# A change to a kernel

A Trainium2 kernel in Tile for eight cores. Each change is traced through the code before it is run; then its result is given, and at the end why.

## The inputs

From the reference program:

~~~python
D_MODEL = 1024
BATCH = 1
SEQ = 256
DEPTH = 2
CHUNK = 64
D_MIX = D_MODEL
N_SUB = 3
EPS = 1e-6
D_FF = ((8 * D_MODEL // 3 + 127) // 128) * 128
M_HEADS = 4
M_DQK = D_MODEL // 16
M_DV = D_MODEL // 8
M_WIDTH = M_HEADS * M_DV
GATE_CAP = 15.0
CONV_WIDTH = D_MODEL // 4
CONV_K = 3
A_HEADS = 4
A_KV_HEADS = 2
A_GROUP = A_HEADS // A_KV_HEADS
A_DH = D_MODEL // 16
A_WIDTH = A_HEADS * A_DH
WINDOW = 128
WIN_CHUNKS = WINDOW // CHUNK
N_BUCKETS = 32
MAX_DISTANCE = 128
SPLIT_SIZES = (M_HEADS * M_DQK, M_HEADS * M_DQK, M_WIDTH, M_HEADS, M_HEADS, M_WIDTH,
               CONV_WIDTH, CONV_WIDTH, CONV_WIDTH,
               A_HEADS * A_DH, A_KV_HEADS * A_DH, A_KV_HEADS * A_DH)
P_IN = sum(SPLIT_SIZES)
kernel_name = 'hybrid_mlstm_conv_swa_block'
_drawn_inputs = setup_float32
def setup_float32(seed: int = 0) -> dict:
    key = jax.random.key(0)
    ks = jax.random.split(key, 18)
    f32 = jnp.float32
    D = D_MODEL
    def nrm(k, shape, scale):
        return jax.random.normal(k, shape, f32) * scale
    return {
        'x': nrm(ks[0], (BATCH, SEQ, D), 1.0),
        'c': nrm(ks[1], (BATCH, D), 1.0),
        'ada_w': nrm(ks[2], (DEPTH, D, N_SUB * 3 * D), 0.5 * D ** -0.5),
        'ada_b': nrm(ks[3], (DEPTH, N_SUB * 3 * D), 0.01),
        'norm_pre': 1.0 + nrm(ks[4], (DEPTH, N_SUB, D), 0.05),
        'norm_post': 1.0 + nrm(ks[5], (DEPTH, N_SUB, D), 0.05),
        'ffn_w_gate': nrm(ks[6], (DEPTH, 2, D, D_FF), D ** -0.5),
        'ffn_w_up': nrm(ks[7], (DEPTH, 2, D, D_FF), D ** -0.5),
        'ffn_w_down': nrm(ks[8], (DEPTH, 2, D_FF, D), D_FF ** -0.5),
        'w_in': nrm(ks[9], (DEPTH, D, P_IN), D ** -0.5),
        'mlstm_igate_bias': nrm(ks[10], (DEPTH, M_HEADS), 0.1),
        'mlstm_fgate_bias': jnp.linspace(3.0, 6.0, M_HEADS, dtype=f32)[None, :]
                            + nrm(ks[11], (DEPTH, M_HEADS), 0.1),
        'mlstm_head_norm': 1.0 + nrm(ks[12], (DEPTH, M_WIDTH), 0.05),
        'conv_w': nrm(ks[13], (DEPTH, CONV_K, CONV_WIDTH), CONV_K ** -0.5),
        'attn_sinks': nrm(ks[14], (DEPTH, A_HEADS), 0.5),
        'rel_bias_table': nrm(ks[15], (N_BUCKETS, A_HEADS), 0.5),
        'w_out': nrm(ks[16], (DEPTH, D_MIX, D), D_MIX ** -0.5),
    }
def setup_float32(seed=0):
    import zlib
    import numpy as np
    out = dict(_drawn_inputs(seed))
    spreads = {}
    factors = {'mlstm_igate_bias': 64.0, 'attn_sinks': 8.0}
    for name, (base, spread) in spreads.items():
        noise = np.random.default_rng([zlib.crc32(name.encode()), seed]).standard_normal(out[name].shape)
        drawn = base * np.exp(spread * noise) if base else spread * noise
        out[name] = jnp.asarray(drawn.astype(out[name].dtype))
    for name, factor in factors.items():
        out[name] = (out[name] * factor).astype(out[name].dtype)
    return out
def setup_inputs():
    return {k: jnp.asarray(v).astype(jnp.bfloat16) for k, v in setup_float32(0).items()}
~~~

## The kernel

This version passes the check below.

~~~python
import ml_dtypes
import numpy as np
import concourse.bass as bass
from concourse import mybir
BF = mybir.dt.bfloat16
F32 = mybir.dt.float32
I32 = mybir.dt.int32
A = mybir.AluOpType
AF = mybir.ActivationFunctionType
AX = mybir.AxisListType
RG = [list(range(8))]
EPS = 1e-6
NB = 2
T = 128
DFF = 2816
FS = DFF // 8
FBLK = [(0, 128), (128, 128), (256, 96)]
MAGIC = float(0x5F3759DF)
def input_shard_spec():
    c = ("core_a", "core_b", "hbm")
    return {
        "ffn_w_gate": (None, None, None, c),
        "ffn_w_up": (None, None, None, c),
        "ffn_w_down": (None, None, c, None),
        "w_out": (None, c, None),
    }
def _bucket(rel):
    n = np.abs(rel)
    large = 8 + (np.log(np.maximum(n, 1) / 8) / np.log(128 / 8) * 8).astype(np.int32)
    large = np.minimum(large, 15)
    return (rel > 0).astype(np.int32) * 16 + np.where(n < 8, n, large)
def _consts():
    ident = np.eye(128, dtype=np.float32)
    s = np.arange(128)
    tri = np.where(s[:, None] > s[None, :], 1e30, 0.0).astype(np.float32)
    i = np.arange(128)[:, None]
    j = np.arange(256)[None, :]
    kc, qc = j // 64 - 2, i // 64
    amask = np.where((kc == qc) | (kc == qc - 1), 0.0, -1e30).astype(np.float32)
    rel = np.arange(384) - 255
    oh = (np.arange(32)[:, None] == _bucket(rel)[None, :]).astype(np.float32)
    return ident, tri, amask, oh
def kernel(tc, ins, outs):
    nc = tc.nc
    V, S, PE, SP, G = nc.vector, nc.scalar, nc.tensor, nc.sync, nc.gpsimd
    out = outs[0]
    pid = nc.partition_id()
    own = bass.ds(pid * 128, 128)
    from contextlib import ExitStack
    with ExitStack() as es:
        cst = es.enter_context(tc.sbuf_pool(name="cst", bufs=1))
        wk = es.enter_context(tc.sbuf_pool(name="wk", bufs=2))
        psp = es.enter_context(tc.psum_pool(name="psp", bufs=1))
        drp = nc.dram_tensor("bias_scratch", [2, 128, 384], BF)
        ET = mybir.EngineType
        es.enter_context(tc.manual_schedule(engines={ET.PE, ET.Activation, ET.DVE, ET.SP, ET.Pool}))
        def bank(tag, bufs, dt=F32):
            return psp.tile([128, 512 if dt == F32 else 1024], dt, name="ps_" + tag, tag=tag, bufs=bufs)
        def pa():
            return bank("A", 3)
        def pb():
            return bank("B", 2)
        def py_():
            return bank("Y", 2)
        c_id, c_tri, c_am, c_oh = _consts()
        kcst = cst.tile([128, 512], BF, name="kcst")
        ident, trim, am = kcst[:, 0:128], kcst[:, 128:256], kcst[:, 256:512]
        ohb = cst.tile([32, 384], BF, name="ohb")
        ones = cst.tile([128, 128], BF, name="ones")
        o1024 = cst.tile([128, 128], BF, name="o1024")
        o128 = cst.tile([128, 128], BF, name="o128")
        onesf = cst.tile([128, 128], F32, name="onesf")
        kc = cst.tile([128, 2], F32, name="kc")
        S.preload_act_table_set("natural_log_exp_and_others")
        V.memset(kc[:, 0:1], EPS)
        V.memset(kc[:, 1:2], 15.0)
        def after(i, *deps):
            for d in deps:
                tc.add_manual_dep(
                    i.ins, d.ins.name,
                    mybir.DependencyInfo(mybir.DependencyClass.Sync, mybir.DependencyReason.DATA),
                    reason="order",
                )
        chain = []
        def load(out, in_):
            d = SP.dma_start(out=out, in_=in_)
            chain.append(d)
            if len(chain) > 6:
                after(d, chain[-4 if len(chain) < 24 else -3])
        c8 = cst.tile([8, 128], BF, name="c8")
        k_cst = np.concatenate([c_id, c_tri, c_am], axis=1).astype(ml_dtypes.bfloat16)
        xs = cst.tile([32, 1024], BF, name="xs")
        vr0 = cst.tile([96, 128], BF, name="vr0")
        vr1 = cst.tile([72, 128], BF, name="vr1")
        vr2 = cst.tile([72, 128], BF, name="vr2")
        adw = [cst.tile([128, 3, 8, 384], BF, name=f"adw{l}") for l in range(2)]
        def load_ada(l, i):
            src = ins["ada_w"][l].rearrange("(k p) f -> p k f", p=128)
            for hk in range(2):
                k = slice(hk * 4, hk * 4 + 4)
                load(adw[l][:, i, k], src[:, k, bass.ds(pid * 384 + i * 3072, 384)])
        wg, wu, wd = [], [], []
        for s in range(4):
            wg.append(cst.tile([128, 8, FS], BF, name=f"wg{s}"))
            wu.append(cst.tile([128, 8, FS], BF, name=f"wu{s}"))
            wd.append(cst.tile([128, 3, 1024], BF, name=f"wd{s}"))
        def load_ffn(s):
            l, i = divmod(s, 2)
            for hk in range(2):
                for w, n in ((wg, "ffn_w_gate"), (wu, "ffn_w_up")):
                    k = slice(hk * 4, hk * 4 + 4)
                    load(w[s][:, k], ins[n][l, i].rearrange("(k p) f -> p k f", p=128)[:, k])
            load(wd[s][:, 0:2], ins["ffn_w_down"][l, i, 0:256].rearrange("(k p) f -> p k f", p=128))
            load(wd[s][0:96, 2], ins["ffn_w_down"][l, i, 256:352])
        win = [cst.tile([128, 8, 384], BF, name=f"win{l}") for l in range(2)]
        w8 = [cst.tile([128, 8, 8], BF, name=f"w8{l}") for l in range(2)]
        wo = [cst.tile([128, 1024], BF, name=f"wo{l}") for l in range(2)]
        for l in range(2):
            G.memset(win[l][:, :, 192:256], 0.0)
            G.memset(win[l][:, :, 320:384], 0.0)
        def load_win(l):
            src = ins["w_in"][l].rearrange("(k p) f -> p k f", p=128)
            load(w8[l][:], src[:, :, 1024:1032])
            load(wo[l][:], ins["w_out"][l])
            prev = []
            def ld(c0, n, off):
                if c0 == 0:
                    prev[:] = chain[-3:-1]
                d = SP.dma_start(out=win[l][:, :, c0:c0 + n], in_=src[:, :, bass.ds(off, n)])
                after(d, prev[-2])
                prev.append(d)
            with tc.If(pid < 4) as c1:
                ld(0, 64, pid * 64)
                ld(64, 64, pid * 64 + 256)
                ld(128, 128, pid * 128 + 1032)
                ld(256, 128, pid * 128 + 512)
            with c1.Else():
                with tc.If(pid < 6) as c2:
                    ld(0, 128, pid * 128 + (1544 - 512))
                    ld(128, 128, pid * 128 + (1800 - 512))
                    ld(256, 128, pid * 128 + (2056 - 512))
                with c2.Else():
                    ld(0, 128, pid * 128 + (2312 - 768))
                    ld(128, 64, pid * 64 + (2568 - 384))
                    ld(256, 64, pid * 64 + (2696 - 384))
        SP.dma_start(out=c8[:], in_=ins["c"].rearrange("a (k p) -> (a k) p", p=128))
        S.dma_start(out=kcst[:], in_=nc.inline_tensor(k_cst, name="k_cst")[:, :])
        load_ada(0, 0)
        for b in range(NB):
            S.dma_start(out=xs[b * 16:b * 16 + 16], in_=ins["x"][0, bass.ds(pid * 16 + b * 128, 16)])
        S.dma_start(out=vr1[0:72], in_=ins["ada_b"][0].rearrange("(k p) -> k p", p=128))
        S.dma_start(out=vr0[0:48], in_=ins["norm_pre"].rearrange("l s (k p) -> (l s k) p", p=128))
        S.dma_start(out=vr0[48:96], in_=ins["norm_post"].rearrange("l s (k p) -> (l s k) p", p=128))
        gs_b = cst.tile([128, 3, 8], BF, name="gs_b")
        gb = cst.tile([128, 2, 2], F32, name="gb")
        sk = cst.tile([128, 2, 2], F32, name="sk")
        nsk = cst.tile([128, 2, 2], F32, name="nsk")
        tb_ = cst.tile([32, 4], BF, name="tb_")
        h4 = pid % 4
        g2 = pid % 2
        load_ffn(0)
        SP.dma_start(out=tb_[:], in_=ins["rel_bias_table"][:, :])
        SP.dma_start(out=ohb[:], in_=nc.inline_tensor(c_oh.astype(ml_dtypes.bfloat16), name="k_oh")[:, :])
        for j, n in enumerate(("mlstm_igate_bias", "mlstm_fgate_bias", "attn_sinks")):
            SP.dma_start(out=gs_b[:, j], in_=ins[n].rearrange("l h -> (l h)").unsqueeze(0).to_broadcast([128, 8]))
        vr3 = cst.tile([8, 128], BF, name="vr3")
        SP.dma_start(out=vr3[0:2], in_=ins["mlstm_head_norm"][:, bass.ds((pid % 4) * 128, 128)])
        SP.dma_start(out=vr3[2:8], in_=ins["conv_w"].rearrange("l k f -> (l k) f")[:, bass.ds((pid % 2) * 128, 128)])
        def loads1():
            load_ada(0, 1)
            load_win(0)
        def loads2():
            load_ada(0, 2)
            bias_back()
            load_ffn(1)
        def loads3():
            SP.dma_start(out=vr2[:], in_=ins["ada_b"][1].rearrange("(k p) -> k p", p=128))
            load_ada(1, 0)
            load_ffn(2)
            load_ada(1, 1)
            load_win(1)
            load_ada(1, 2)
            load_ffn(3)
        V.memset(ones[:], 1.0)
        V.memset(o1024[:], 1.0 / 1024)
        V.memset(o128[:], 1.0 / 128)
        V.memset(onesf[:], 1.0)
        def sigmoid(o, x, scale=-1.0):
            S.activation(o, x, AF.Exp, scale=scale)
            S.activation(o, o, AF.Ln, bias=1.0)
            S.activation(o, o, AF.Exp, scale=-1.0)
        cT = cst.tile([128, 8], BF, name="cT")
        pt = bank("T", 1, BF)
        PE.transpose(pt[:, 0:8], c8[:], ident[0:8, 0:8])
        cf = wk.tile([128, 2, 8], F32, name="cf")
        V.tensor_scalar(cf[:, 0], pt[:, 0:8], -80.0, None, op0=A.max)
        sigmoid(cf[:, 1], cf[:, 0])
        V.tensor_tensor(cT[:], pt[:, 0:8], cf[:, 1], op=A.mult)
        vc0 = cst.tile([128, 96], F32, name="vc0")
        vc1 = cst.tile([128, 72], F32, name="vc1")
        vc3 = cst.tile([128, 8], F32, name="vc3")
        vc2 = cst.tile([128, 72], F32, name="vc2")
        def vtrans(vc, vr, n):
            p = bank("T", 1, BF)
            PE.transpose(p[:, 0:n], vr[0:n], ident[0:n, 0:n])
            V.tensor_copy(vc[:, 0:n], p[:, 0:n])
        av = cst.tile([128, 6, 8], F32, name="av")
        bv = cst.tile([128, 6, 8], F32, name="bv")
        cv = cst.tile([128, 6, 8], F32, name="cv")
        def exchange(*xs_):
            outs_ = [x[0] for x in xs_]
            with tc.collective(replica_groups=RG, shared_outs=outs_, sems=len(xs_)) as cc:
                incs = []
                for (dst, src, kind), r in zip(xs_, cc.sems):
                    pat = {"repeat": "R p f -> S p R f"} if kind == "ag" else {"rearrange": "R p S f -> S p R f"}
                    incs.append(cc.remote_dma_broadcast_einops(dst, src, remote_sem=r, **pat))
                for (dst, src, kind), r, inc in zip(xs_, cc.sems, incs):
                    cc.wait_inc(r, inc, acquire=[dst])
        msg = {}
        def mods_mm(s):
            l, i = divmod(s, 3)
            pm = bank("T", 1)
            for q in range(3):
                for k in range(8):
                    PE.matmul(pm[:, q:q + 1], lhsT=adw[l][:, i, k, q * 128:q * 128 + 128], rhs=cT[:, k:k + 1], start=k == 0, stop=k == 7)
            ms = wk.tile([128, 3], F32, name="ms")
            V.tensor_copy(ms[:], pm[:, 0:3])
            mg = wk.tile([128, 8, 3], F32, name="mg")
            msg[s] = mg
            return (mg[:], ms[:], "ag")
        def mods_post(s):
            l, i = divmod(s, 3)
            vb = (vc1, vc2)[l]
            mm = wk.tile([128, 8, 3], F32, name="mm")
            V.tensor_tensor(mm[:], msg[s][:], vb[:, 24 * i:24 * i + 24].rearrange("p (r f) -> p r f", f=3), op=A.add)
            m = mm[:].rearrange("p r f -> p (r f)")
            V.scalar_tensor_tensor(av[:, s], m[:, 8:16], 1.0, vc0[:, 8 * s:8 * s + 8], op0=A.add, op1=A.mult)
            V.tensor_copy(bv[:, s], m[:, 0:8])
            V.scalar_tensor_tensor(cv[:, s], m[:, 16:24], 1.0, vc0[:, 48 + 8 * s:56 + 8 * s], op0=A.add, op1=A.mult)
        xT = [cst.tile([128, 8, 16], F32, name=f"xT{b}") for b in range(NB)]
        hsh = [None] * NB
        def bk(v):
            return v.unsqueeze(2).to_broadcast([128, 8, 16])
        def tk(v):
            return v.unsqueeze(1).to_broadcast([128, 8, 16])
        def sqr(src, nm):
            sq = wk.tile([128, 8, 16], BF, name="sq" + nm)
            S.activation(sq[:], src, AF.Square)
            return sq
        def stats(sq, p=None):
            p = bank("Y", 2) if p is None else p
            for k in range(8):
                PE.matmul(p[:, 0:16], lhsT=o1024[:], rhs=sq[:, k], start=k == 0, stop=k == 7)
            return p
        def rsq(p, nm):
            r = wk.tile([128, 16], F32, name="rs" + nm)
            S.activation(r[:], p[:, 0:16], AF.Ln, bias=kc[:, 0:1])
            S.activation(r[:], r[:], AF.Exp, scale=-0.5)
            return r
        def t816(nm, dt=F32):
            return wk.tile([128, 8, 16], dt, name=nm)
        def new_h(b):
            hsh[b] = wk.tile([128, 8, 16], BF, name=f"hsh{b}")
        def apply_h(b, s, xa, r):
            u = t816("hu")
            V.tensor_tensor(u[:], xa[:], tk(r[:]), op=A.mult)
            V.tensor_tensor(hsh[b][:], u[:], bk(bv[:, s]), op=A.add)
        ysrc = [None] * NB
        class Steps:
            def __init__(self, d):
                self.d = d
            def __call__(self, *names):
                for n in names:
                    if n in self.d:
                        self.d[n]()
        ALL = "total sq1 cy st1 ln1 ex1 tt x sq2 xa st2 ln2 ex2 u h".split()
        def P2(b, s, yr):
            st = {}
            def total():
                py = bank("Y", 2)
                for r in range(8):
                    PE.matmul(py[:, 0:128], lhsT=ident, rhs=yr[:, r], start=r == 0, stop=r == 7)
                st["py"] = py[:, 0:128].rearrange("p (k t) -> p k t", k=8)
                st["ps"] = bank("Y", 2)
            def stat():
                st["p"] = stats(st["sq"], st["ps"])
            def ln(nm):
                st["r"] = wk.tile([128, 16], F32, name="rs" + nm)
                S.activation(st["r"][:], st["p"][:, 0:16], AF.Ln, bias=kc[:, 0:1])
            def ex():
                S.activation(st["r"][:], st["r"][:], AF.Exp, scale=-0.5)
            def xa():
                st["xa"] = t816("xa")
                V.tensor_tensor(st["xa"][:], xT[b][:], bk(av[:, s + 1]), op=A.mult)
            def sqa():
                st["sq"] = sqr(st["py"], "a")
            def cy():
                st["cy"] = t816("cy")
                V.tensor_tensor(st["cy"][:], st["py"], bk(cv[:, s]), op=A.mult)
            def sqb():
                st["sq"] = sqr(xT[b][:], "b")
            def hu():
                st["u"] = t816("hu")
                V.tensor_tensor(st["u"][:], st["xa"][:], tk(st["r"][:]), op=A.mult)
            def hb():
                V.tensor_tensor(hsh[b][:], st["u"][:], bk(bv[:, s + 1]), op=A.add)
            def tt():
                st["tt"] = t816("tt")
                V.tensor_tensor(st["tt"][:], st["cy"][:], tk(st["r"][:]), op=A.mult)
            def xadd():
                V.tensor_tensor(xT[b][:], xT[b][:], st["tt"][:], op=A.add)
            d = dict(total=total, sq1=sqa, cy=cy, st1=stat, ln1=lambda: ln("a"), ex1=ex, tt=tt, x=xadd)
            if s < 5:
                d.update(sq2=sqb, xa=xa, st2=stat, ln2=lambda: ln("b"), ex2=ex, u=hu, h=hb)
            return Steps(d)
        def warm(n):
            p = bank("T", 1)
            for _ in range(n):
                PE.matmul(p[:, 0:512], lhsT=ident, rhs=kcst[:], start=True, stop=True)
        def down(b, wt, rhs):
            ys = wk.tile([128, 8, 8, 16], BF, name=f"ys{b}", bufs=1)
            ps = [pb(), pb()]
            for hb in range(2):
                for jj in range(4):
                    fb = hb * 4 + jj
                    PE.matmul(ps[hb][:, jj * 128:jj * 128 + 128], lhsT=wt(fb), rhs=rhs, start=True, stop=True)
                evac(ys, ps, hb)
            ysrc[b] = ys[:].rearrange("p s j i -> p s (j i)")
        def hblk(hT, k):
            return hT[:, :, k * 16:k * 16 + 16]
        def ffn1(b, s, f, hT, z):
            act = wk.tile([128, 3, 128], BF, name="act")
            g01, gu2, u01 = pa(), pa(), pa()
            def mm(o_, w, j):
                o, n = FBLK[j]
                for k in range(8):
                    PE.matmul(o_[0:n], lhsT=w[:, k, o:o + n], rhs=hblk(hT, k), start=k == 0, stop=k == 7)
            gc = wk.tile([128, 384], F32, name="gc")
            sg = wk.tile([128, 384], F32, name="sg")
            c01, c2 = (slice(0, 128), slice(0, 256)), (slice(0, 96), slice(256, 384))
            actf = act[:].rearrange("p j t -> p (j t)")
            def sig(c, i):
                if i == 0:
                    S.activation(sg[c], gc[c], AF.Exp, scale=-1.0)
                elif i == 1:
                    S.activation(sg[c], sg[c], AF.Ln, bias=1.0)
                else:
                    S.activation(sg[c], sg[c], AF.Exp, scale=-1.0)
            mm(g01[:, 0:128], wg[f], 0)
            mm(g01[:, 128:256], wg[f], 1)
            V.tensor_scalar(gc[c01], g01[c01], -80.0, None, op0=A.max)
            z("total", "sq1", "cy")
            mm(gu2[:, 0:128], wg[f], 2)
            sig(c01, 0)
            V.tensor_scalar(gc[c2], gu2[0:96, 0:128], -80.0, None, op0=A.max)
            sig(c01, 1)
            z("st1", "ln1")
            mm(u01[:, 0:128], wu[f], 0)
            sig(c01, 2)
            z("ex1")
            sig(c2, 0)
            V.tensor_tensor(gc[c01], gc[c01], sg[c01], op=A.mult)
            mm(u01[:, 128:256], wu[f], 1)
            sig(c2, 1)
            z("tt")
            sig(c2, 2)
            mm(gu2[:, 128:256], wu[f], 2)
            V.tensor_tensor(actf[c01], gc[c01], u01[c01], op=A.mult)
            z("x", "sq2")
            V.tensor_tensor(gc[c2], gc[c2], sg[c2], op=A.mult)
            z("xa")
            V.tensor_tensor(actf[c2], gc[c2], gu2[0:96, 128:256], op=A.mult)
            ys = wk.tile([128, 8, 8, 16], BF, name=f"ys{b}", bufs=1)
            ps = [pb(), pb()]
            def dn(hb, k):
                n = FBLK[k][1]
                for jj in range(4):
                    fb = hb * 4 + jj
                    PE.matmul(ps[hb][:, jj * 128:jj * 128 + 128], lhsT=wd[f][0:n, k, fb * 128:fb * 128 + 128], rhs=act[0:n, k], start=k == 0 and jj == 0, stop=k == 2, skip_group_check=True)
            dn(0, 0)
            dn(0, 1)
            z("st2", "ln2", "ex2", "u", "h")
            dn(1, 0)
            dn(0, 2)
            evac(ys, ps, 0)
            dn(1, 1)
            dn(1, 2)
            evac(ys, ps, 1)
            ysrc[b] = ys[:].rearrange("p s j i -> p s (j i)")
        def evac(ys, ps, hb):
            for eng, j0, j1 in (((S, 0, 4),), ((V, 0, 2), (S, 2, 4)))[hb]:
                dst = ys[:, :, hb * 4 + j0:hb * 4 + j1, :].rearrange("p s j i -> p j s i")
                src = ps[hb][:, j0 * 128:j1 * 128].rearrange("p (j s i) -> p j s i", j=j1 - j0, s=8)
                (S.copy if eng is S else V.tensor_copy)(dst, src)
        wrep = [cst.tile([128, 2, 8, 128], BF, name=f"wrep{l}") for l in range(2)]
        kT = [cst.tile([64, 256], BF, name=f"kT{l}") for l in range(2)]
        vv = [cst.tile([128, 2, 128], BF, name=f"vv{l}") for l in range(2)]
        Gc = [cst.tile([128, 256], F32, name=f"Gc{l}") for l in range(2)]
        Mx = [cst.tile([128, 256], F32, name=f"Mx{l}") for l in range(2)]
        acol = [cst.tile([128, 2], F32, name=f"acol{l}") for l in range(2)]
        uc = [cst.tile([128, 258], F32, name=f"uc{l}") for l in range(2)]
        akT = [cst.tile([128, 256], BF, name=f"akT{l}") for l in range(2)]
        vz = [cst.tile([128, 2, 192], BF, name=f"vz{l}") for l in range(2)]
        bias = cst.tile([128, 2, 256], F32, name="bias")
        for l in range(2):
            G.memset(uc[l][:, 0:2], 0.0)
            G.memset(vz[l][:], 0.0)
        bbs = []
        def bias_out():
            tb2 = cst.tile([32, 2], BF, name="tb2")
            V.tensor_copy(tb2[:], tb_[:, bass.ds(g2 * 2, 2)])
            for h in range(2):
                p = bank("T", 1)
                PE.matmul(p[:, 0:384], lhsT=tb2[:, h:h + 1].to_broadcast([32, 128]), rhs=ohb[:], start=True, stop=True)
                rb = wk.tile([128, 384], BF, name="rb")
                V.tensor_copy(rb[:], p[:, 0:384])
                SP.dma_start(out=drp[h], in_=rb[:])
        def bias_back():
            for h in range(2):
                bb = wk.tile([128, 256], BF, name="bb")
                SP.dma_start(out=bb[:], in_=bass.AP(drp, h * 128 * 384 + 127, [[383, 128], [1, 256]]))
                bbs.append(bb)
        def mixer_setup():
            for l in range(2):
                V.tensor_copy(gb[:, l, 0:1], gs_b[:, 0, bass.ds(h4 + 4 * l, 1)])
                V.tensor_copy(gb[:, l, 1:2], gs_b[:, 1, bass.ds(h4 + 4 * l, 1)])
                V.tensor_copy(sk[:, l], gs_b[:, 2, bass.ds(g2 * 2 + 4 * l, 2)])
            V.tensor_scalar(nsk[:], sk[:], -1.0, None, op0=A.mult)
            vtrans(vc3, vr3, 8)
        def make_wrep(l):
            for q in range(2):
                G.tensor_copy(wrep[l][:, q], w8[l][:, :, bass.ds(h4 + 4 * q, 1)].to_broadcast([128, 8, 128]))
        def proj(o_, w, hT):
            for k in range(8):
                PE.matmul(o_, lhsT=w[:, k], rhs=hblk(hT, k), start=k == 0, stop=k == 7)
        class Lazy:
            def __init__(self, make):
                self.make, self.t = make, None
            def __getitem__(self, k):
                if self.t is None:
                    self.t = self.make()
                return self.t[k]
        def sb(n, shape=(128, 128), dt=F32, **k):
            return Lazy(lambda: wk.tile(list(shape), dt, name=n, **k))
        def held(t):
            G.memset(t[:, 0:1] if len(t.shape) == 2 else t[:, 0, 0:1], 0.0)
            return t
        def mlstm(b, l, hT, mx):
            tb = slice(b * 128, b * 128 + 128)
            w = win[l]
            tf, ti, ab, jk, mt, fl, gs, da, ng = map(sb, ("tf", "ti", "ab", "jk", "mt", "fl", "gs", "da", "ng"))
            D = sb("D", (128, 2, 128))
            P = sb("P", (128, 2, 128), BF)
            qT = sb("qT", (64, 128), BF)
            vf = sb("vf", dt=BF)
            sn = sb("sn", dt=BF)
            if b == 0:
                fl, gs = (held(wk.tile([128, 128], F32, name=n)) for n in ("fl", "gs"))
                P = held(wk.tile([128, 2, 128], BF, name="P"))
            else:
                tf, ti = (held(wk.tile([128, 128], F32, name=n)) for n in ("tf", "ti"))
            pf, pi_, po, pv, pk = (Lazy(pa) for _ in range(5))
            if b == 0:
                pi_, pk = po, pf
            st = {}
            def act(o, i, f, **k):
                return lambda: S.activation(o[:], i[:], f, **k)
            def qTc():
                V.tensor_copy(qT[:], pv[0:64, 0:128])
            def kTc():
                V.tensor_copy(kT[l][:, tb], pv[64:128, 0:128])
            def scG():
                gi = 0.0 if b == 0 else Gc[l][:, 127:128]
                V.tensor_tensor_scan(Gc[l][:, tb], onesf[:], tf[:], gi, op0=A.mult, op1=A.add)
            def scM():
                mi = -1e30 if b == 0 else Mx[l][:, 127:128]
                V.tensor_tensor_scan(Mx[l][:, tb], onesf[:], ab[:], mi, op0=A.mult, op1=A.max)
            def fpc():
                for j in range(b + 1):
                    PE.matmul(pk[:, 256 + j * 128:256 + j * 128 + 128], lhsT=kT[l][:, j * 128:j * 128 + 128], rhs=qT[:], start=True, stop=True)
            def vtT():
                st["vt"] = bank("T", 1, BF)
                PE.transpose(st["vt"][:, 0:128], vf[:], ident)
            def fD():
                if b == 1:
                    S.activation(D[:, 0], Mx[l][:, tb], AF.Exp, scale=-1.0, bias=acol[l][:, 0:1])
                S.activation(D[:, b], mt[:], AF.Exp, scale=-1.0, bias=acol[l][:, b:b + 1])
            def fP():
                for j in range(b + 1):
                    V.scalar_tensor_tensor(P[:, j], pk[:, 256 + j * 128:256 + j * 128 + 128], 0.125, D[:, j], op0=A.mult, op1=A.mult)
            def pdn():
                st["pq"] = bank("B", 2)
                for c, lt in ((128, lambda j: ones[:]), (0, lambda j: vv[l][:, j])):
                    for j in range(b + 1):
                        PE.matmul(st["pq"][:, c:c + 128], lhsT=lt(j), rhs=P[:, j], start=j == 0, stop=j == b)
            def pq(c):
                return st["pq"][:, c:c + 128]
            return Steps(dict(
                pf=lambda: proj(pf[:, 0:128], wrep[l][:, 1], hT),
                tfc=lambda: V.tensor_scalar(tf[:], pf[:, 0:128], gb[:, l, 1:2], -600.0, op0=A.add, op1=A.max),
                pi=lambda: proj(pi_[:, 0:128], wrep[l][:, 0], hT),
                tic=lambda: V.tensor_scalar(ti[:], pi_[:, 0:128], gb[:, l, 0:1], -600.0, op0=A.add, op1=A.max),
                Ef=act(tf, tf, AF.Exp, scale=-2.0 / 15),
                Lf=act(tf, tf, AF.Ln, bias=1.0),
                Xf=act(tf, tf, AF.Exp, scale=-1.0),
                E2f=act(tf, tf, AF.Exp, scale=-30.0, bias=kc[:, 1:2]),
                L2f=act(tf, tf, AF.Ln, bias=1.0),
                Ei=act(ti, ti, AF.Exp, scale=-2.0 / 15),
                Li=act(ti, ti, AF.Ln, bias=1.0),
                Xi=act(ti, ti, AF.Exp, scale=-1.0),
                qk=lambda: proj(pv[:, 0:128], w[:, :, 0:128], hT),
                v=lambda: proj(po[:, 128:256], w[:, :, 256:384], hT),
                o=lambda: proj(po[:, 256:384], w[:, :, 128:256], hT),
                qTc=qTc, kTc=kTc, G=scG, M=scM,
                ab=lambda: V.scalar_tensor_tensor(ab[:], ti[:], 30.0, Gc[l][:, tb], op0=A.mult, op1=A.add),
                pc=fpc,
                vfc=lambda: S.copy(vf[:], po[:, 128:256]),
                vtT=vtT,
                vvc=lambda: S.copy(vv[l][:, b], st["vt"][:, 0:128]),
                mt=lambda: V.tensor_tensor(mt[:], Mx[l][:, tb], trim, op=A.add),
                jk=lambda: V.scalar_tensor_tensor(jk[:], ab[:], 1.0, ident, op0=A.mult, op1=A.mult, accum_out=acol[l][:, b:b + 1]),
                D=fD,
                fl=lambda: V.tensor_tensor(fl[:], Gc[l][:, tb], Mx[l][:, tb], op=A.subtract),
                flE=act(fl, fl, AF.Exp, bias=kc[:, 1:2]),
                P=fP, pdn=pdn,
                abs=lambda: S.activation(da[:], pq(128), AF.Abs),
                sn=lambda: S.activation(sn[:], pq(0), AF.Square),
                pm=lambda: PE.matmul(pq(256), lhsT=o128[:], rhs=sn[:], start=True, stop=True),
                gs0=lambda: V.tensor_scalar(gs[:], po[:, 256:384], -80.0, None, op0=A.max),
                gs1=act(gs, gs, AF.Exp, scale=-1.0),
                gs2=act(gs, gs, AF.Ln, bias=1.0),
                gs3=act(gs, gs, AF.Exp, scale=-1.0),
                dmax=lambda: V.tensor_tensor(da[:], da[:], fl[:], op=A.max),
                dsq=lambda: V.scalar_tensor_tensor(da[:], da[:], EPS, da[:], op0=A.mult, op1=A.mult),
                add=lambda: V.tensor_tensor(da[:], da[:], pq(256), op=A.add),
                Ln=act(da, da, AF.Ln),
                Exp=act(da, da, AF.Exp, scale=-0.5),
                ng=lambda: V.scalar_tensor_tensor(ng[:], pq(0), vc3[:, l:l + 1], gs[:], op0=A.mult, op1=A.mult),
                mx=lambda: V.tensor_tensor(mx[:], da[:], ng[:], op=A.mult),
            ))
        def conv(b, l, hT, mx):
            o = 2 + b * 128
            w = win[l]
            pb3, pcx = Lazy(pa), Lazy(pa)
            u = uc[l]
            cw = 2 + 3 * l
            x_ = sb("xsc")
            y = sb("yc")
            def c2():
                proj(pcx[:, 0:128], w[:, :, 128:256], hT)
                proj(pcx[:, 128:256], w[:, :, 256:384], hT)
            def fy():
                V.tensor_scalar(y[:], u[:, o:o + 128], vc3[:, cw + 2:cw + 3], None, op0=A.mult)
                V.scalar_tensor_tensor(y[:], u[:, o - 1:o + 127], vc3[:, cw + 1:cw + 2], y[:], op0=A.mult, op1=A.add)
                V.scalar_tensor_tensor(y[:], u[:, o - 2:o + 126], vc3[:, cw:cw + 1], y[:], op0=A.mult, op1=A.add)
                V.tensor_tensor(mx[:], pb3[:, 0:128], y[:], op=A.mult)
            return Steps(dict(
                c1=lambda: proj(pb3[:, 0:128], w[:, :, 0:128], hT),
                c2=c2,
                x=lambda: S.copy(x_[:], pcx[:, 128:256]),
                u=lambda: V.tensor_tensor(u[:, o:o + 128], pcx[:, 0:128], x_[:], op=A.mult),
                y=fy,
            ))
        def attn(b, l, hT, mx):
            tb = slice(b * 128, b * 128 + 128)
            w = win[l]
            nk = 128 * (b + 1)
            j0 = 256 - nk
            pcs, p2, p3 = Lazy(pa), Lazy(pa), Lazy(pa)
            qz = sb("qz", (128, 2, 128), BF)
            vf = sb("vfa", dt=BF)
            pp = sb("pp", (128, 2, 256), BF, bufs=1)
            if b == 0:
                pp = held(wk.tile([128, 2, 256], BF, name="pp", bufs=1))
            pT = sb("pT", (128, 2, 256), BF, bufs=1)
            ss = sb("ss", (128, 2, 256), bufs=1)
            m = sb("m", (128, 2, 2))
            rr = sb("rr", (128, 2, 4))
            st = {}
            def kc_():
                S.copy(akT[l][0:64, tb], p2[0:64, 0:128])
                S.copy(akT[l][64:128, tb], p2[0:64, 0:128])
            def qzc():
                V.memset(qz[:], 0.0)
                V.tensor_copy(qz[0:64, 0], p3[0:64, 0:128])
                V.tensor_copy(qz[64:128, 1], p3[64:128, 0:128])
            def fpc():
                for h in range(2):
                    PE.matmul(pcs[:, h * 256:h * 256 + nk], lhsT=qz[:, h], rhs=akT[l][:, 0:nk], start=True, stop=True)
            def fss():
                if b == 0 and l == 0:
                    for h in range(2):
                        V.tensor_tensor(bias[:, h], bbs[h][:], am, op=A.add)
                V.scalar_tensor_tensor(ss[:, :, 0:nk], pcs[:].rearrange("p (h k) -> p h k", h=2)[:, :, 0:nk], 0.125, bias[:, :, j0:256], op0=A.mult, op1=A.add)
            def vt():
                st["vt"] = bank("T", 1, BF)
                PE.transpose(st["vt"][:, 0:128], vf[:], ident)
            def fmax():
                V.tensor_reduce(m[:, :, 0:1], ss[:, :, 0:nk], axis=AX.X, op=A.max)
                V.scalar_tensor_tensor(m[:, :, 1], m[:, :, 0], -1.0, nsk[:, l], op0=A.mult, op1=A.min)
            def fex():
                for h in range(2):
                    S.activation(ss[:, h, 0:nk], ss[:, h, 0:nk], AF.Exp, bias=m[:, h, 1:2], accum_out=rr[:, h, 0:1])
                    S.activation(rr[:, h, 1:2], sk[:, l, h:h + 1], AF.Exp, bias=m[:, h, 1:2])
            def frr():
                V.tensor_tensor(rr[:, :, 2], rr[:, :, 0], rr[:, :, 1], op=A.add)
                V.reciprocal(rr[:, :, 3], rr[:, :, 2])
            def fpp():
                for h in range(2):
                    V.tensor_scalar(pp[:, h, 0:nk], ss[:, h, 0:nk], rr[:, h, 3:4], None, op0=A.mult)
            def fpt():
                st["pt"] = bank("T", 1, BF)
                for h in range(2):
                    for j in range(b + 1):
                        PE.transpose(st["pt"][:, h * 256 + j * 128:h * 256 + j * 128 + 128], pp[:, h, j * 128:j * 128 + 128], ident)
            def fpo():
                st["po"] = bank("B", 2)
                for h in range(2):
                    for j in range(b + 1):
                        c0 = 64 if h == 0 else 0
                        PE.matmul(st["po"][:, 0:128], lhsT=vz[l][:, j, c0:c0 + 128], rhs=pT[:, h, j * 128:j * 128 + 128], start=h == 0 and j == 0, stop=h == 1 and j == b)
            return Steps(dict(
                k=lambda: proj(p2[:, 0:128], w[:, :, 128:256], hT),
                kc=kc_,
                q=lambda: proj(p3[:, 0:128], w[:, :, 0:128], hT),
                qzc=qzc,
                v=lambda: proj(p2[:, 128:256], w[:, :, 256:384], hT),
                vf=lambda: S.copy(vf[:], p2[:, 128:256]),
                pc=fpc, ss=fss, vt=vt,
                vzc=lambda: V.tensor_copy(vz[l][:, b, 64:128], st["vt"][:, 0:64]),
                max=fmax, ex=fex, rr=frr, pp=fpp, pt=fpt,
                pT=lambda: V.tensor_copy(pT[:, :, 0:nk], st["pt"][:, 0:512].rearrange("p (h k) -> p h k", h=2)[:, :, 0:nk]),
                po=fpo,
                mx=lambda: V.tensor_copy(mx[:], st["po"][:, 0:128]),
            ))
        ORDER = dict(
            m=dict(
                A="a.pf a.tfc a.Ef a.pi a.tic a.Lf z.total z.sq1 z.cy a.Ei a.Xf a.qk z.st1 a.E2f a.Li z.ln1 a.L2f z.ex1 a.Xi a.v a.o a.qTc a.kTc a.G z.tt a.ab z.x a.pc a.vfc a.vtT z.sq2 a.M z.xa a.vvc z.st2 W2 z.ln2 a.mt a.jk z.ex2 a.D z.u a.fl z.h a.gs0 a.P a.flE a.gs1 a.gs2 a.gs3",
                B="a.pdn a.abs a.sn a.dmax a.ng a.pm a.dsq a.add a.Ln a.Exp a.mx b.pf b.tfc b.Ef b.pi b.tic b.Lf b.Ei b.Xf",
                C="b.qk b.E2f b.Li b.L2f b.Xi b.v b.o b.qTc b.kTc b.G b.ab b.pc b.vfc b.vtT z.total b.M z.sq1 z.cy b.vvc b.mt b.jk z.st1 b.D z.ln1 b.fl b.gs0 z.ex1 b.P z.tt b.pdn z.x b.flE b.abs b.sn z.sq2 b.dmax b.pm z.st2 W2 p.post z.xa b.dsq z.ln2 b.add b.gs1 z.ex2 b.gs2 b.Ln z.u b.gs3 b.Exp z.h b.ng b.mx",
            ),
            c=dict(
                A="a.c1 z.total z.sq1 z.cy a.c2 z.st1 z.ln1 z.ex1 z.tt z.x z.sq2 z.xa z.st2 z.ln2 a.x z.ex2 z.u z.h a.u a.y W4",
                B="",
                C="b.c1 b.c2 b.x b.u b.y W4 z.total z.sq1 z.cy z.st1 z.ln1 z.ex1 z.tt z.x z.sq2 p.post z.xa z.st2 z.ln2 z.ex2 z.u z.h",
            ),
            t=dict(
                A="a.k a.kc z.total a.q z.sq1 z.cy a.qzc z.st1 z.ln1 a.v z.ex1 a.pc a.vf z.tt z.x z.sq2 a.vt z.xa a.ss z.st2 W2 z.ln2 a.max z.ex2 z.u z.h a.ex a.vzc a.rr a.pp",
                B="a.pt a.pT a.po a.mx",
                C="b.k b.kc b.q b.qzc b.v b.pc b.vf b.ss b.vt b.max b.ex b.vzc W2 z.total z.sq1 z.cy b.rr b.pp z.st1 z.ln1 z.ex1 b.pt z.tt z.x z.sq2 b.pT p.post z.xa b.po z.st2 b.mx z.ln2 z.ex2 z.u z.h",
            ),
        )
        def run(order, env):
            for w in order.split():
                if w[0] == "W":
                    warm(int(w[1:]))
                else:
                    p, n = w.split(".")
                    if p != "z":
                        assert n in env[p].d, w
                    env[p](n)
        def arms(part, envs):
            with tc.If(pid < 4) as c1:
                run(ORDER["m"][part], envs["m"])
            with c1.Else():
                with tc.If(pid < 6) as c2:
                    run(ORDER["c"][part], envs["c"])
                with c2.Else():
                    run(ORDER["t"][part], envs["t"])
        def roles(b, l, hT):
            mx = held(wk.tile([128, 128], BF, name=f"mx{b}"))
            return mx, {r: f(b, l, hT, mx) for r, f in (("m", mlstm), ("c", conv), ("t", attn))}
        m0 = mods_mm(0)
        exchange(m0)
        px = bank("T", 1, BF)
        for k in range(8):
            PE.transpose(px[:, k * 32:k * 32 + 32], xs[:, k * 128:k * 128 + 128], ident[0:32, 0:32])
        for b in range(NB):
            V.tensor_copy(xT[b][:], px[:, 0:256].rearrange("p (k b t) -> p k b t", k=8, b=2)[:, :, b])
        vtrans(vc1, vr1, 72)
        vtrans(vc0, vr0, 96)
        for q in (48, 64, 72, 88):
            V.tensor_scalar(vc0[:, q:q + 8], vc0[:, q:q + 8], 0.5, None, op0=A.mult)
        sqs = [sqr(xT[b][:], "b") for b in range(NB)]
        sts = [stats(q) for q in sqs]
        rss = [rsq(p, "b") for p in sts]
        loads1()
        mods_post(0)
        hT = [None, None]
        def new_hT(b):
            hT[b] = wk.tile([128, 8, 128], BF, name=f"hT{b}", tag=f"rx{b}")
            return (hT[b][:], hsh[b][:].rearrange("p k t -> p (k t)"), "ag")
        for b in range(NB):
            new_h(b)
            xa = t816("xa")
            V.tensor_tensor(xa[:], xT[b][:], bk(av[:, 0]), op=A.mult)
            apply_h(b, 0, xa, rss[b])
        exchange(new_hT(0), new_hT(1))
        warm(5)
        def a2a(b):
            yr = wk.tile([128, 8, 128], BF, name=f"yr{b}", tag=f"rx{b}")
            return yr, (yr[:], ysrc[b], "a2a")
        def ffn_step(b, s, ex, z):
            l, i = divmod(s, 3)
            ffn1(b, s, 2 * l + i // 2, hT[b], z)
        def next_mods(s):
            if s == 5:
                return []
            if s == 2:
                vtrans(vc2, vr2, 72)
            return [mods_mm(s + 1)]
        def tail_of(b, s, yr):
            if s < 5:
                new_h(b)
            return P2(b, s, yr)
        none = Steps({})
        yr1 = None
        for s in range(6):
            l, i = divmod(s, 3)
            z = none
            if s > 0:
                h0 = new_hT(0)
                if i == 1:
                    mx0, ra = roles(0, l, hT[0])
                yr, e = a2a(1)
                exchange(h0, e)
                z = tail_of(1, s - 1, yr)
            if i != 1:
                ffn_step(0, s, None, z)
                mm = next_mods(s)
                warm(2)
                if s == 0:
                    bias_out()
                    loads2()
                    mixer_setup()
                yr, e = a2a(0)
                exchange(*([new_hT(1)] if s > 0 else []), e, *mm)
                if s == 0:
                    make_wrep(0)
                if s == 2:
                    make_wrep(1)
                if mm:
                    mods_post(s + 1)
                z = tail_of(0, s, yr)
                ffn_step(1, s, None, z)
                warm(2)
                if s == 0:
                    loads3()
            else:
                arms("A", {r: dict(a=ra[r], z=z) for r in ra})
                h1 = new_hT(1)
                mx1, rb = roles(1, l, hT[1])
                exchange(h1)
                arms("B", {r: dict(a=ra[r], b=rb[r]) for r in ra})
                down(0, lambda fb: wo[l][:, fb * 128:fb * 128 + 128], mx0[:])
                mm = next_mods(s)
                yr, e = a2a(0)
                exchange(e, *mm)
                z = tail_of(0, s, yr)
                post = Steps(dict(post=lambda: mods_post(s + 1)))
                arms("C", {r: dict(b=rb[r], z=z, p=post) for r in ra})
                down(1, lambda fb: wo[l][:, fb * 128:fb * 128 + 128], mx1[:])
                warm(1)
        def out_src(b):
            xb = t816("xb", BF)
            V.tensor_copy(xb[:], xT[b][:])
            pt = bank("A", 3, BF)
            for k in range(8):
                PE.transpose(pt[0:16, k * 128:k * 128 + 128], xb[:, k], ident)
            xt = wk.tile([16, 1024], BF, name="xt", bufs=1)
            V.tensor_copy(xt[:, 0:512], pt[0:16, 0:512])
            S.copy(xt[:, 512:1024], pt[0:16, 512:1024])
            og = adw[b][0:16].rearrange("p a k f -> p (a k f)")[:, 0:8192].rearrange("p (r f) -> p r f", r=8)
            return og, (og, xt[:], "ag")
        def out_dst(b, og):
            SP.dma_start(out=out[0, b * 128:b * 128 + 128].rearrange("(r i) f -> i r f", i=16), in_=og)
        yr = wk.tile([128, 8, 128], BF, name="yr1", tag="rx1")
        xg0, ex0 = out_src(0)
        exchange((yr[:], ysrc[1], "a2a"), ex0)
        P2(1, 5, yr)(*ALL)
        out_dst(0, xg0)
        xg1, ex1 = out_src(1)
        exchange(ex1)
        out_dst(1, xg1)
~~~

## The check

Each version is built for the chip and then run in the instruction-level simulator with its race detector on. The run must end, and the outputs must be finite and agree with the reference within bounds. A version can fail by a data race, a semaphore race, a deadlock, NaN or inf, wrong values, a read of memory that it has not written, or a refusal by the build. The simulator fills memory that was never written with NaN and refuses most reads of bytes that still belong to an earlier tile. Tile gives a tile its slot at its first write; tiles of one tag take their slots in the order in which the code first writes them, while other ready work may be reordered; a deadlock over slots is found when the kernel is built. The race detector takes semaphore waits and drains, with what follows from them, as order. Queue order serves between TensorE's matmuls and transposes, except in the row-tile case below; on another engine it does not order a compute instruction's write after an earlier compute instruction's read, whatever the distance. It also counts as data races, when nothing orders them, two engines on one PSUM bank and 32-partition quadrant, reads included; two matmuls from different row tiles of one tiling mode into one bank and quadrant; and two Pool instructions in which different Q7 cores both read or both write the same 16 partitions, the cores being counted from each operand's start partition. A wait on an engine's compute instruction covers its earlier compute instructions. Most reads of SBUF or PSUM bytes last written under another tensor's name are refused, padding included.

## Change 1, to the kernel above

~~~diff
--- before.py
+++ after.py
@@ -317,15 +317,13 @@
             p = bank("T", 1)
             for _ in range(n):
                 PE.matmul(p[:, 0:512], lhsT=ident, rhs=kcst[:], start=True, stop=True)
-        def down(b, wt, rhs):
-            ys = wk.tile([128, 8, 8, 16], BF, name=f"ys{b}", bufs=1)
+        def down(b, wt, rhs, ys):
             ps = [pb(), pb()]
             for hb in range(2):
                 for jj in range(4):
                     fb = hb * 4 + jj
                     PE.matmul(ps[hb][:, jj * 128:jj * 128 + 128], lhsT=wt(fb), rhs=rhs, start=True, stop=True)
                 evac(ys, ps, hb)
-            ysrc[b] = ys[:].rearrange("p s j i -> p s (j i)")
         def hblk(hT, k):
             return hT[:, :, k * 16:k * 16 + 16]
         def ffn1(b, s, f, hT, z):
@@ -442,10 +440,10 @@
                 return self.t[k]
         def sb(n, shape=(128, 128), dt=F32, **k):
             return Lazy(lambda: wk.tile(list(shape), dt, name=n, **k))
-        def held(t):
-            G.memset(t[:, 0:1] if len(t.shape) == 2 else t[:, 0, 0:1], 0.0)
+        def held(t, e=G):
+            e.memset(t[:, 0:1] if len(t.shape) == 2 else t[:, 0, 0:1], 0.0)
             return t
-        def mlstm(b, l, hT, mx):
+        def mlstm(b, l, hT, mx, banks):
             tb = slice(b * 128, b * 128 + 128)
             w = win[l]
             tf, ti, ab, jk, mt, fl, gs, da, ng = map(sb, ("tf", "ti", "ab", "jk", "mt", "fl", "gs", "da", "ng"))
@@ -462,6 +460,10 @@
             pf, pi_, po, pv, pk = (Lazy(pa) for _ in range(5))
             if b == 0:
                 pi_, pk = po, pf
+            else:
+                pi_, pk = pf, pf
+                po, pv, pf = banks
+                pi_ = pk = pf
             st = {}
             def act(o, i, f, **k):
                 return lambda: S.activation(o[:], i[:], f, **k)
@@ -538,10 +540,10 @@
                 ng=lambda: V.scalar_tensor_tensor(ng[:], pq(0), vc3[:, l:l + 1], gs[:], op0=A.mult, op1=A.mult),
                 mx=lambda: V.tensor_tensor(mx[:], da[:], ng[:], op=A.mult),
             ))
-        def conv(b, l, hT, mx):
+        def conv(b, l, hT, mx, banks):
             o = 2 + b * 128
             w = win[l]
-            pb3, pcx = Lazy(pa), Lazy(pa)
+            pb3, pcx = banks[0:2]
             u = uc[l]
             cw = 2 + 3 * l
             x_ = sb("xsc")
@@ -561,12 +563,12 @@
                 u=lambda: V.tensor_tensor(u[:, o:o + 128], pcx[:, 0:128], x_[:], op=A.mult),
                 y=fy,
             ))
-        def attn(b, l, hT, mx):
+        def attn(b, l, hT, mx, banks):
             tb = slice(b * 128, b * 128 + 128)
             w = win[l]
             nk = 128 * (b + 1)
             j0 = 256 - nk
-            pcs, p2, p3 = Lazy(pa), Lazy(pa), Lazy(pa)
+            pcs, p2, p3 = banks
             qz = sb("qz", (128, 2, 128), BF)
             vf = sb("vfa", dt=BF)
             pp = sb("pp", (128, 2, 256), BF, bufs=1)
@@ -635,19 +637,19 @@
             ))
         ORDER = dict(
             m=dict(
-                A="a.pf a.tfc a.Ef a.pi a.tic a.Lf z.total z.sq1 z.cy a.Ei a.Xf a.qk z.st1 a.E2f a.Li z.ln1 a.L2f z.ex1 a.Xi a.v a.o a.qTc a.kTc a.G z.tt a.ab z.x a.pc a.vfc a.vtT z.sq2 a.M z.xa a.vvc z.st2 W2 z.ln2 a.mt a.jk z.ex2 a.D z.u a.fl z.h a.gs0 a.P a.flE a.gs1 a.gs2 a.gs3",
-                B="a.pdn a.abs a.sn a.dmax a.ng a.pm a.dsq a.add a.Ln a.Exp a.mx b.pf b.tfc b.Ef b.pi b.tic b.Lf b.Ei b.Xf",
-                C="b.qk b.E2f b.Li b.L2f b.Xi b.v b.o b.qTc b.kTc b.G b.ab b.pc b.vfc b.vtT z.total b.M z.sq1 z.cy b.vvc b.mt b.jk z.st1 b.D z.ln1 b.fl b.gs0 z.ex1 b.P z.tt b.pdn z.x b.flE b.abs b.sn z.sq2 b.dmax b.pm z.st2 W2 p.post z.xa b.dsq z.ln2 b.add b.gs1 z.ex2 b.gs2 b.Ln z.u b.gs3 b.Exp z.h b.ng b.mx",
+                A="a.pf a.tfc a.Ef a.pi a.tic a.Lf z.total z.sq1 z.cy a.Ei a.Xf a.qk z.st1 a.E2f a.Li z.ln1 a.L2f z.ex1 a.Xi a.v a.o a.qTc a.kTc a.G z.tt a.ab z.x a.pc a.vfc a.vtT z.sq2 a.M z.xa a.vvc z.st2 W3 z.ln2 a.mt a.jk z.ex2 a.D z.u a.fl z.h a.gs0 a.P a.flE a.gs1 W2",
+                B="a.pdn a.abs a.sn a.gs2 a.dmax a.dsq a.pm a.add a.gs3 a.Ln a.Exp a.ng b.pf b.tfc b.Ef b.pi b.tic a.mx b.Lf b.qk b.Ei b.Xf a.down b.v b.E2f b.Li b.o b.L2f b.Xi",
+                C="b.qTc b.kTc b.G b.ab b.pc b.vfc b.vtT z.total b.M z.sq1 z.cy b.vvc b.mt b.jk z.st1 b.D z.ln1 b.fl b.gs0 z.ex1 b.P z.tt b.pdn z.x b.flE b.abs b.sn z.sq2 b.dmax b.pm z.st2 W2 p.post z.xa b.dsq z.ln2 b.add b.gs1 z.ex2 b.gs2 b.Ln z.u b.gs3 b.Exp z.h b.ng b.mx b.down",
             ),
             c=dict(
                 A="a.c1 z.total z.sq1 z.cy a.c2 z.st1 z.ln1 z.ex1 z.tt z.x z.sq2 z.xa z.st2 z.ln2 a.x z.ex2 z.u z.h a.u a.y W4",
-                B="",
-                C="b.c1 b.c2 b.x b.u b.y W4 z.total z.sq1 z.cy z.st1 z.ln1 z.ex1 z.tt z.x z.sq2 p.post z.xa z.st2 z.ln2 z.ex2 z.u z.h",
+                B="a.down",
+                C="b.c1 b.c2 b.x b.u b.y b.down W3 z.total z.sq1 z.cy z.st1 z.ln1 z.ex1 z.tt z.x z.sq2 p.post z.xa z.st2 z.ln2 z.ex2 z.u z.h",
             ),
             t=dict(
-                A="a.k a.kc z.total a.q z.sq1 z.cy a.qzc z.st1 z.ln1 a.v z.ex1 a.pc a.vf z.tt z.x z.sq2 a.vt z.xa a.ss z.st2 W2 z.ln2 a.max z.ex2 z.u z.h a.ex a.vzc a.rr a.pp",
-                B="a.pt a.pT a.po a.mx",
-                C="b.k b.kc b.q b.qzc b.v b.pc b.vf b.ss b.vt b.max b.ex b.vzc W2 z.total z.sq1 z.cy b.rr b.pp z.st1 z.ln1 z.ex1 b.pt z.tt z.x z.sq2 b.pT p.post z.xa b.po z.st2 b.mx z.ln2 z.ex2 z.u z.h",
+                A="a.k a.kc z.total a.q z.sq1 z.cy a.qzc z.st1 z.ln1 a.v z.ex1 a.pc a.vf z.tt z.x z.sq2 a.vt z.xa a.ss z.st2 W3 z.ln2 a.max z.ex2 z.u z.h a.ex a.vzc a.rr a.pp",
+                B="a.pt a.pT a.po a.mx a.down",
+                C="b.k b.kc b.q b.qzc b.v b.pc b.vf b.ss b.vt b.max b.ex b.vzc W2 z.total z.sq1 z.cy b.rr b.pp z.st1 z.ln1 z.ex1 b.pt z.tt z.x z.sq2 b.pT p.post z.xa b.po z.st2 b.mx b.down z.ln2 z.ex2 z.u z.h",
             ),
         )
         def run(order, env):
@@ -669,7 +671,14 @@
                     run(ORDER["t"][part], envs["t"])
         def roles(b, l, hT):
             mx = held(wk.tile([128, 128], BF, name=f"mx{b}"))
-            return mx, {r: f(b, l, hT, mx) for r, f in (("m", mlstm), ("c", conv), ("t", attn))}
+            ys = wk.tile([128, 8, 8, 16], BF, name=f"ys{b}", bufs=1)
+            G.memset(ys[:, 0, 0, 0:1], 0.0)
+            ysrc[b] = ys[:].rearrange("p s j i -> p s (j i)")
+            banks = [Lazy(pa) if b == 0 else held(pa(), V) for _ in range(3)]
+            rs = {r: f(b, l, hT, mx, banks if b or r == "m" else [Lazy(pa) for _ in range(3)]) for r, f in (("m", mlstm), ("c", conv), ("t", attn))}
+            for r in rs.values():
+                r.d["down"] = lambda: down(b, lambda fb: wo[l][:, fb * 128:fb * 128 + 128], mx[:], ys)
+            return rs
         m0 = mods_mm(0)
         exchange(m0)
         px = bank("T", 1, BF)
@@ -720,9 +729,9 @@
             z = none
             if s > 0:
                 h0 = new_hT(0)
+                yr, e = a2a(1)
                 if i == 1:
-                    mx0, ra = roles(0, l, hT[0])
-                yr, e = a2a(1)
+                    ra = roles(0, l, hT[0])
                 exchange(h0, e)
                 z = tail_of(1, s - 1, yr)
             if i != 1:
@@ -749,17 +758,15 @@
             else:
                 arms("A", {r: dict(a=ra[r], z=z) for r in ra})
                 h1 = new_hT(1)
-                mx1, rb = roles(1, l, hT[1])
+                rb = roles(1, l, hT[1])
                 exchange(h1)
                 arms("B", {r: dict(a=ra[r], b=rb[r]) for r in ra})
-                down(0, lambda fb: wo[l][:, fb * 128:fb * 128 + 128], mx0[:])
                 mm = next_mods(s)
                 yr, e = a2a(0)
                 exchange(e, *mm)
                 z = tail_of(0, s, yr)
                 post = Steps(dict(post=lambda: mods_post(s + 1)))
                 arms("C", {r: dict(b=rb[r], z=z, p=post) for r in ra})
-                down(1, lambda fb: wo[l][:, fb * 128:fb * 128 + 128], mx1[:])
                 warm(1)
         def out_src(b):
             xb = t816("xb", BF)
~~~

### Trace

**Step 1. Hunks in order.**
- `down` takes `ys` as an argument and no longer creates it or sets `ysrc`.
- `held` takes an engine, with `G` as default.
- `mlstm` takes `banks`; for b=1, `po, pv, pf = banks; pi_ = pk = pf` (PSUM tag A, 3 slots).
- `conv` and `attn` take their A banks from `banks`.
- `ORDER`: `a.down`/`b.down` enter the arms (tag B), b's projections and gate chain move from C to B, `a.gs2`/`a.gs3` move from A to B, and warm counts change (tag T).
- `roles` creates `ys{b}`, marks it with a Pool memset, sets `ysrc[b]`, builds `banks` (b=1: three memset by VectorE), adds `down`, and returns only the dict.
- Main loop: `a2a(1)` moves before `roles(0)`; both outer `down` calls go.

**Step 2. Names and Python.** Do `mx0`, `mx1` survive anywhere? Their only uses were the two removed calls. `run` asserts `n in env[p].d`; `r.d["down"]` is set for all three roles. The lambda closes over the `b, l, mx, ys` of one `roles` call, so the two calls do not mix. Inside `mlstm` the closures read `po, pv, pf, pi_, pk` after the last assignment, so the odd line `pi_, pk = pf, pf` has no effect.

**Step 3. Does every core write all of `ys`?** B: m has `a.down`, c is `"a.down"`, t ends in `a.down`. C: all three have `b.down`. `evac` hb=0 writes j 0–3 on ScalarE, hb=1 writes j 4–5 on VectorE and 6–7 on ScalarE, so 8×8×16 is covered. The marked element `ys[:, 0, 0, 0:1]` is overwritten by the hb=0 copy, and Tile orders that copy after the memset. The exchange reads no unwritten byte.

**Step 4. `ys` slot (bufs=1) and `ysrc`.** Could `roles` replace a source not yet sent?
- s=1, `roles(0)`: old `ys0` was sent by `a2a(0)` at s=0; `a2a(1)` reads only `ysrc[1]`, still the ffn one.
- s=1, `roles(1)`: comes after `exchange(h0, e)`, whose `e` holds the old `ysrc[1]`.
- s=4: the same two relations with s=3.
- s=2: `a2a(1)` takes the `ysrc[1]` set by `roles(1)`, written by `b.down` in C.

Pool's memset of `ys1` must await the finished send of `e`. Is that a cycle? The exchange is written before the memset on every core, and its sends need readiness for that same exchange, not for the later `exchange(h1)`. It costs time only.

**Step 5. Tag A slots.** For b=0, m uses `pf, po, pv` (three Lazy tiles; the Lazy `banks` handed to it are never indexed). c makes two, t three. At `roles(1)` three new tiles are first written by `e.memset`, taking all three slots. Does anything from A outlive arm A? m: last reads are `a.P` (`pk`) and `a.gs0` (`po`), both in A; `gs1..gs3` work on SBUF. t: `a.ss` reads `pcs`, `a.vf` reads `p2`, both in A. c: `a.y` in A. All three slots come free without anything later in the code.

From there to the end of C, who else asks for A? `down` uses B, `z` uses Y, `warm`, `vtT` and `mods_mm` use T. No fourth A tile is needed; the next `ffn1` comes after C.

**Step 6. Legality of the memset.** The tile is F32 [128,512], the operand `t[:, 0:1]`. VectorE may write PSUM in a 4-byte dtype, as the PSUM page of the Trainium skill says; Pool could not, and `V` is passed. Such a write does not change `has_written`, but every `proj` starts with `start=k == 0`, so no sum lands on the zero.

**Step 7. b=1 columns of `pf`.** `pf` and `pi_` now both use columns 0:128. Order in B: `b.pf b.tfc b.Ef b.pi b.tic`. `tfc` reads before `pi` is issued, and the read-before-write on one tile gets a semaphore. `tic` reads the input gate. Then `fpc` (C) writes 256:384 and 384:512, after `tic`. `po` has v at 128:256 and o at 256:384; `pv` has qk at 0:128. Each group closes before the next begins on TensorE, so a cleared bit spoils no open sum and data stays.

**Step 8. Values carried from B to C.** `qk`, `v`, `o` are written in B and read in C by `qTc`, `kTc`, `vfc`, `gs0`: their banks were first written outside the arms. `tf`, `ti` for b=1 are `held`. `qT`, `vf`, `D`, `P`, `gs`, `fl` of b=1 first appear in C. For b=0, A to B carries `gs`, `fl`, `P`, all held. Nothing Lazy crosses an arm boundary.

**Step 9. Order within m's B.** `gs2` then `gs3` precede `ng`; `dmax, dsq, pm, add, Ln, Exp` precede `mx`; `pm` needs only `sn`. `pm` with `start=True` at column 256 clears bits, not the numerator that `ng` reads later. `a.mx` precedes `a.down`. The b chain runs Ef, Lf, Xf, E2f, L2f and Ei, Li, Xi; G in C uses the finished `tf`. `ab` follows G.

**Step 10. Tag B (2 slots).** m: `pq` holds one; its last reader `a.ng` comes before `a.down`. `ps[0]` takes the other and `ps[1]` waits for `pq`, whose readers are earlier. In C `b.pdn` follows `a.down`'s evacuations, and `b.down` follows `b.ng`. t: `po` is read by `mx` before `down`. c: only `ps`. No cycle.

**Step 11. Tag T (1 slot).** t's A: `a.vt ... W3 ... a.vzc`: warm must wait for `vzc` on VectorE. Can VectorE get there? It needs `ss` (from `pc`), `max`, then `u`, `h` from `ex2`, from `st2`: all TensorE work before W3. So it does. m's added W2 follows `vvc`. c's W3 has no T reader pending.

**Step 12. Engine pairs on a bank.** C: `vfc` (ScalarE) and `gs0` (VectorE) read `po`; `evac` hb=1 has VectorE and ScalarE on one bank. Tile serializes same-bank pairs within a tensor. Pool memsets start at partition 0 over 128 partitions, so each core keeps its own share.

**Step 13. Weighing.** No new tag or larger shape appears. The riskiest new access is the three PSUM tiles held across B and C with all A slots taken; it closes because `banks` serves every b=1 request and b=0's last A reads lie in arm A. Next is `ys1` being marked early, closed by `exchange(h0, e)` standing before `roles(1)`. The forecast is a pass, with residual doubt about slot handling over conditional arms.

Verdict before the run: it passes the check (chance of passing: 83 in 100).

### Result

The version passed the check.

## Why change 1 passed

A near version deadlocked:

~~~text
concourse.bass_interp.DeadlockException: Deadlock detected!
Tile ps_A_1345 (needed by I-1344, BassTileConditionalBlock from kernel.py::668) is waiting for a slot of tag 'A' of pool 'psp' (bufs=3); all of that tag's slots are held by ps_A_1062, ps_A_1064, ps_A_1066.
If the tiles on a line above must be live at the same time, raise bufs= for their tag or give some of them another tag.
Core 0 deadlocked waiting for tile slot ps_A_1345 (space=PSUM, bytes=262144, tag=Some("A_psp_108")) in instruction I-1344
~~~

From that version to this one:

~~~diff
--- before.py
+++ after.py
@@ -444,5 +444,5 @@
             e.memset(t[:, 0:1] if len(t.shape) == 2 else t[:, 0, 0:1], 0.0)
             return t
-        def mlstm(b, l, hT, mx):
+        def mlstm(b, l, hT, mx, banks):
             tb = slice(b * 128, b * 128 + 128)
             w = win[l]
@@ -463,5 +463,5 @@
             else:
                 pi_, pk = pf, pf
-                po, pv, pf = held(pa(), V), held(pa(), V), held(pa(), V)
+                po, pv, pf = banks
                 pi_ = pk = pf
             st = {}
@@ -541,8 +541,8 @@
                 mx=lambda: V.tensor_tensor(mx[:], da[:], ng[:], op=A.mult),
             ))
-        def conv(b, l, hT, mx):
+        def conv(b, l, hT, mx, banks):
             o = 2 + b * 128
             w = win[l]
-            pb3, pcx = Lazy(pa), Lazy(pa)
+            pb3, pcx = banks[0:2]
             u = uc[l]
             cw = 2 + 3 * l
@@ -564,10 +564,10 @@
                 y=fy,
             ))
-        def attn(b, l, hT, mx):
+        def attn(b, l, hT, mx, banks):
             tb = slice(b * 128, b * 128 + 128)
             w = win[l]
             nk = 128 * (b + 1)
             j0 = 256 - nk
-            pcs, p2, p3 = Lazy(pa), Lazy(pa), Lazy(pa)
+            pcs, p2, p3 = banks
             qz = sb("qz", (128, 2, 128), BF)
             vf = sb("vfa", dt=BF)
@@ -675,5 +675,6 @@
             G.memset(ys[:, 0, 0, 0:1], 0.0)
             ysrc[b] = ys[:].rearrange("p s j i -> p s (j i)")
-            rs = {r: f(b, l, hT, mx) for r, f in (("m", mlstm), ("c", conv), ("t", attn))}
+            banks = [Lazy(pa) if b == 0 else held(pa(), V) for _ in range(3)]
+            rs = {r: f(b, l, hT, mx, banks if b or r == "m" else [Lazy(pa) for _ in range(3)]) for r, f in (("m", mlstm), ("c", conv), ("t", attn))}
             for r in rs.values():
                 r.d["down"] = lambda: down(b, lambda fb: wo[l][:, fb * 128:fb * 128 + 128], mx[:], ys)
~~~

The risky place is tag A of `psp`, which has three slots. At b=1 the mLSTM projections `qk`, `v`, `o` move from part C to part B, so their banks, here first written before the arms, must stay live from B through C. All three slots are then held for that whole stretch, and no other b=1 request for tag A may fall inside it.

The near version took the three banks inside `mlstm` with `held(pa(), V), held(pa(), V), held(pa(), V)`, while conv and attn kept `Lazy(pa)`. Its message shows that result: `ps_A_1345`, needed by a `BassTileConditionalBlock`, waits for tag A while three earlier A tiles hold all slots. By the line numbers of the diffs, line 668 is the inner `with tc.If(pid < 6) as c2:`, whose two arms are conv and attn. The asker is therefore a conv or attn tile first written inside its arm, and at b=1 those roles ask for tag A only in part C.

Here `held(pa(), V) for _ in range(3)` makes the three banks once in `roles`. At b=1 every role receives them: `pb3, pcx = banks[0:2]`, `pcs, p2, p3 = banks`, `po, pv, pf = banks`. `pi_ = pk = pf`, which the near version had too, saves two more requests. At b=0 nothing in A-tagged PSUM is read after part A (`a.gs0`, `a.P`, `a.ss`, `a.vf`, `a.y` are all there), so the three slots come free first.

On a chip. No chip run of this version is shown, and a pass in the simulator leaves that open.

The trace in hindsight. The forecast was right. Steps 5 and 13 decided it: three A slots, three shared b=1 banks, no b=0 reader of A past part A. Step 5 did not spell out that conv and attn reuse the same three tiles through `banks`; step 13 says it with "serves every b=1 request".

Step 8 holds: `b.gs0`, `b.fl`, `b.P` stand in C. Its list of what A carries to B leaves out attn's `pp`, which is held at b=0. Step 10's two-slot count and step 11's T order hold. 

The pass settles the closing doubt about slots over conditional arms, and the early mark of `ys1`. The claim that its memset costs "time only" is not run separately.

To carry over. When tiles must live across several conditional blocks and fill all slots of a tag, check that every arm takes its tiles from that one set and that no arm first-writes another tile of the tag before the last of those blocks ends.
